# A change to a kernel

A Trainium2 kernel in raw Bass. Each change is traced through the code before it is run; then its result is given, and at the end why.

## The inputs

From the reference program:

~~~python
D_MODEL = 1024
BATCH = 1
SEQ = 512
DEPTH = 1
S5_WIDTH = D_MODEL // 2
S5_GROUP = 16
S5_GROUPS = S5_WIDTH // S5_GROUP
S5_STATE = 64
DT_MIN = 1e-3
DT_MAX = 1e-1
RET_HEADS = 4
RET_DK = D_MODEL // 8
RET_DV = 2 * RET_DK
RET_QK_WIDTH = RET_HEADS * RET_DK
RET_V_WIDTH = RET_HEADS * RET_DV
RET_CHUNK = 128
ROPE_BASE = 10000.0
N_EXPERTS = 32
TOP_K = 4
D_FF = D_MODEL
SWIGLU_ALPHA = 1.702
SWIGLU_LIMIT = 7.0
MOE_BLOCK = 128
NORM_EPS = 1e-5
IN_WIDTH = S5_WIDTH + 2 * RET_QK_WIDTH + 2 * RET_V_WIDTH + 2 * D_MODEL
SPLIT_POINTS = (
    S5_WIDTH,
    S5_WIDTH + RET_QK_WIDTH,
    S5_WIDTH + 2 * RET_QK_WIDTH,
    S5_WIDTH + 2 * RET_QK_WIDTH + RET_V_WIDTH,
    S5_WIDTH + 2 * RET_QK_WIDTH + 2 * RET_V_WIDTH,
    S5_WIDTH + 2 * RET_QK_WIDTH + 2 * RET_V_WIDTH + D_MODEL,
)
kernel_name = "hybrid_s5_retention_gated_moe"
F32 = jnp.float32
~~~

The reference program's inputs, by name, type and shape:

~~~text
x: float32 [1, 512, 1024]
positions: int32 [1, 512]
norm_mix_g: float32 [1, 1024]
w_in: float32 [1, 1024, 5632]
s5_lambda_re: float32 [1, 32, 64]
s5_lambda_im: float32 [1, 32, 64]
s5_log_dt: float32 [1, 32]
s5_b_re: float32 [1, 32, 64, 16]
s5_b_im: float32 [1, 32, 64, 16]
s5_c_re: float32 [1, 32, 16, 64]
s5_c_im: float32 [1, 32, 16, 64]
s5_d: float32 [1, 512]
s5_w_glu: float32 [1, 512, 512]
s5_b_glu: float32 [1, 512]
ret_gn_g: float32 [1, 1024]
w_branch_s5: float32 [1, 512, 1024]
w_branch_ret: float32 [1, 1024, 1024]
w_out: float32 [1, 1024, 1024]
norm_ffn_g: float32 [1, 1024]
router_w: float32 [1, 1024, 32]
router_b: float32 [1, 32]
expert_w1: float32 [1, 32, 1024, 2048]
expert_b1: float32 [1, 32, 2048]
expert_w2: float32 [1, 32, 1024, 1024]
expert_b2: float32 [1, 32, 1024]
norm_final_g: float32 [1024]
~~~

## The kernel

This version passes the check below. Parts that the changes do not touch are left out, as marked.

~~~python
from contextlib import ExitStack
import numpy as np
import concourse.bass as bass
from concourse import mybir
F32 = mybir.dt.float32
BF16 = mybir.dt.bfloat16
F32R = mybir.dt.float32r
I32 = mybir.dt.int32
U32 = mybir.dt.uint32
ALU = mybir.AluOpType
ACT = mybir.ActivationFunctionType
AX = mybir.AxisListType
P = 128
D = 1024
SEQ = 512
NT = SEQ // P
KD = D // P
S5W = 512
GRP = 16
NG = S5W // GRP
NS = 64
GP = NG // 2
BT = P // GRP
NB = SEQ // BT
HEADS, DK, DV = 4, 128, 256
E, TOPK, DFF = 32, 4, 1024
FT = DFF // P
NA = SEQ * TOPK
EPS = 1e-5
LIMIT, SIG_ALPHA = 7.0, 1.702
CH = 2048
CW = CH // KD
C_U, C_Q, C_K, C_V, C_G, C_GA, C_GB = 0, 2, 4, 6, 10, 14, 18
C_GLU, C_BRET, C_BS5, C_OUT = 22, 23, 27, 29
N_TRUNK = 33
RING = 12
T_SLOTS = (0, 1, 5)
T_HI = (2, 3)
EXPERT_0 = 4
W2C = 4
EC = FT + W2C
N_ITEMS = E + NA // P
AHEAD = 3
N_HI = 4
POOL_SPLITS = (3, 6, 9)
ID_LO = 16
NO_SLOT = 1 << 13
PAR = {}
# ... lines 49 to 53 left out
N_PAR = _at
CST = {}
# ... lines 56 to 61 left out
N_CST = _at
TWO_PI = 2 * np.pi
# ... lines 64 to 66 left out
PI_IN = 3.1415925
ROUND = 1.5 * 2 ** 23
JOBS = []
def _jobs(name, n, engine):
    JOBS.extend((f"{name}{i}", engine) for i in range(n))
# ... lines 72 to 101 left out
LAST_USE = [f"{name}{i}" for name, ids in (
    ("u", (1, 3)), ("q", (1, 3)), ("k", (1, 3)), ("v", (1, 3, 5, 7)), ("g", (1, 3, 5, 7)), ("ga", (1, 3, 5, 7)),
    ("gb", (1, 3, 5, 7)), ("z", (3,)), ("yb", (1, 3, 5, 7)), ("ya", (3, 7)), ("wo", (1, 3, 5, 7))) for i in ids]
JOB = {name: n for n, (name, _) in enumerate(JOBS)}
FIRST_LOADS = ((0, "z3"), (6, "z3"), (2, "yb7"), (3, "yb7"), (7, "ya7"), (8, "wo3"), (9, "wo5"), (11, "wo5"),
               (1, "wo7"), (4, "wo7"), (5, "wo7"), (10, "wo7"))
EMPTIED = []
# ... lines 109 to 112 left out
def build(nc, x, pos, wt, we, par, s5bc, b1, b2, rw, g_ffn, g_fin, cst, dmask, out):
    h2_dram = nc.dram_tensor("h2_rows", (SEQ, D), F32).ap()
    y_dram = nc.dram_tensor("y_rows", (NA, D), F32).ap()
    with ExitStack() as ctx:
        place = {}
        def sb(name, shape, dt=F32):
            return ctx.enter_context(nc.sbuf_tensor(name, shape, dt))
        def large(name, floats):
            t = sb(name, [P, floats])
            place[name] = nc.sbuf_base - 4 * floats
            return t
        def rounded(name, where, start, *shape):
            return nc.alloc_sbuf_tensor_at(name, [P, *shape], F32R, offset=place[where] + 4 * start)
        def sem(name):
            return ctx.enter_context(nc.semaphore(name))
        bank = [ctx.enter_context(nc.psum_tensor(f"bank{i}", [P, 512], F32)) for i in range(8)]
        ring = large("ring", RING * CH)[:, :].rearrange("p (s n) -> p s n", s=RING)
        big = [large(f"big{i}", 4096) for i in range(6)]
# ... lines 131 to 133 left out
        def prm(name, i=None, n=1):
            a, w = PAR[name]
            return par_s[:, a:a + w] if i is None else par_s[:, a + i:a + i + n]
        def con(name):
            a, w = CST[name]
            return cst_s[:, a:a + w]
# ... lines 140 to 142 left out
        w_lo = [rounded(f"w_lo{i}", "ring", i * CH, CH)[:, :] for i in range(RING)]
# ... lines 144 to 161 left out
        x2 = big[0][:, :].rearrange("p (i d) -> p i d", i=NT)
        h2 = big[1][:, :].rearrange("p (i d) -> p i d", i=NT)
        h2T = big[2][:, :].rearrange("p (k t) -> p k t", k=KD)
        s5a = ring[:, 6:8, :].rearrange("p a b -> p (a b)")
        s5b = ring[:, 8:10, :].rearrange("p a b -> p (a b)")
        pbr = s5a[:, 0:2048].rearrange("p (g m c) -> p g m c", g=GP, m=BT)
        pbi = s5a[:, 2048:4096].rearrange("p (g m c) -> p g m c", g=GP, m=BT)
# ... lines 169 to 173 left out
        m0r = big[5][:, :].rearrange("p (r n) -> p r n", r=BT)
        ub = ring[:, 10, :].rearrange("p (g j) -> p g j", g=NG)
        xr = ring[:, 11, 0:1024].rearrange("p (g j) -> p g j", g=GP)
        xi = ring[:, 11, 1024:2048].rearrange("p (g j) -> p g j", g=GP)
        ujr = big[5][:, :].rearrange("p (g r c) -> p g r c", g=NG, r=BT)
        sc1 = big[5][:, 0:1024].rearrange("p (g j) -> p g j", g=GP)
# ... lines 180 to 182 left out
        zg = big[5][:, 2048:4096].rearrange("p (k t) -> p k t", k=4)
        z_hi, z_lo = (rounded(f"z_{n}", "ring", i * CH, 4, SEQ) for n, i in (("hi", 4), ("lo", 10)))
        zg_hi, zg_lo = rounded("zg_hi", "ring", 11 * CH, 4, SEQ), rounded("zg_lo", "big5", 2048, 4, SEQ)
        k7 = ring[:, 4, 0:512]
        s5in = ring[:, 4, 512:1536].rearrange("p (a n) -> p a n", a=4)
        s5p = ring[:, 4, 1536:1536 + 24 * GP].rearrange("p (a n) -> p a n", a=24)
        bb = sb("bb", [P, 2, GP * GRP])
        xe, ye = big[1][:, 0:D], big[1][:, D:2 * D]
        b1_hl = rounded("b1_hl", "big1", 2048, 2 * DFF)[:, :]
        x_hi, x_lo = (rounded(f"x_{n}", "big2", i * D, KD, P) for i, n in enumerate(("hi", "lo")))
        b1_raw = big[2][:, 2048:4096]
        w_hi = [rounded(f"w_hi{i}", f"big{3 + i // 2}", (i % 2) * CH, CH)[:, :] for i in range(N_HI)]
        g_t, l_t, sg_t, gs_t, a_t = (big[5][:, 2 * i * P:2 * (i + 1) * P].rearrange("p (b t) -> p b t", b=2)
                                     for i in range(5))
        a_hi, a_lo = (rounded(f"a_{n}", "big5", (10 + i * FT) * P, FT, P) for i, n in enumerate(("hi", "lo")))
        pick = rounded("pick", "big5", (10 + 2 * FT) * P, P)[:, :]
        yk = [big[i][:, :].rearrange("p (k d) -> p k d", k=TOPK) for i in (1, 2)]
        flat_u = uT[:, :, :].rearrange("p c t -> p (c t)")
        gvec = flat_u[:, 0:D]
        b2_s = flat_u[0:E, D:2 * D]
        ss = sb("ss", [P, 4 * NT])
        stat = sb("stat", [P, NT, 8])
        mv = sb("mv", [P, NT, 4])
        rw_s = sb("rw_s", [P, KD, E])
        at = [0]
        def tmp_tile(rows, *shape):
            n = int(np.prod(shape))
            ap = big[5][0:rows, at[0]:at[0] + n]
            at[0] += n
            names = "abc"[:len(shape)]
            if len(shape) == 1:
                return ap
            return ap.rearrange(f"p ({' '.join(names)}) -> p {' '.join(names)}", **dict(zip(names, shape)))
        lg, cum, hot, gte = (tmp_tile(P, NT, E) for _ in range(4))
        lgT = tmp_tile(E, SEQ)
        before_sum = tmp_tile(P, NT + 1, E)
        oneh, wrk = (tmp_tile(P, NT, TOPK, E) for _ in range(2))
        n_of, n_blocks, end_a, end_b, first = (tmp_tile(P, E) for _ in range(5))
        slot_hi, slot_lo = tmp_tile(P, N_ITEMS + 1), tmp_tile(P, N_ITEMS + 1)
# ... lines 222 to 229 left out
        gTs = big[5][0:E, 4096 - SEQ:4096]
        top_v = sb("top_v", [P, NT, 8])
        top_i = sb("top_i", [P, NT, 8], U32)
        top_f = sb("top_f", [P, NT, 8])
        gate = sb("gate", [P, NT, TOPK])
        negm = sb("negm", [P, NT])
        gsum = sb("gsum", [P, 2 * NT])
# ... lines 237 to 243 left out
        bank_full = sem("bank_full")
        act_emptied, dve_emptied = sem("act_emptied"), sem("dve_emptied")
        act_chain, dve_chain, pool_chain = sem("act_chain"), sem("dve_chain"), sem("pool_chain")
        x_in, x_in2 = [sem(f"x_in{i}") for i in range(NT)], [sem(f"x_again{i}") for i in range(NT)]
# ... lines 248 to 259 left out
        gn_var, gn_std = sem("gn_var"), sem("gn_std")
        h2_ready, h2_out = sem("h2_ready"), sem("h2_out")
        top_ready, gate_exp = sem("top_ready"), sem("gate_exp")
        hot_ready, gte_ready = sem("hot_ready"), sem("gte_ready")
        lgT_ready, digits_ready = sem("lgT_ready"), sem("digits_ready")
        moved = sem("moved")
        get_ready, put_ready = sem("get_ready"), sem("put_ready")
        index_seen = sem("index_seen")
        ye_free = sem("ye_free")
        xe_zero = sem("xe_zero")
        b1_zero, b1_in, b1_ready = sem("b1_zero"), sem("b1_in"), sem("b1_ready")
        pick_ready = sem("pick_ready")
        w_rounded, w_split, w_split_p = sem("w_rounded"), sem("w_split"), sem("w_split_p")
        x_full, x_rounded, x_split = sem("x_full"), sem("x_rounded"), sem("x_split")
        gu_full, gu_empty = sem("gu_full"), sem("gu_empty")
        glu_ready, sg_ready, gs_ready, act_ready = sem("glu_ready"), sem("sig_ready"), sem("gs_ready"), sem("act_ready")
        a_full, a_rounded, a_split = sem("a_full"), sem("a_rounded"), sem("a_split")
        y_full, y_empty = sem("y_full"), sem("y_empty")
        angles, den_ready, neg_c, tab_ready = sem("angles"), sem("den_ready"), sem("neg_c"), sem("tab_ready")
        yk_in = [sem("yk_in0"), sem("yk_in1")]
        summed, fsq, frstd, fin_ready, out_done = sem("summed"), sem("fsq"), sem("frstd"), sem("fin_ready"), sem("out_done")
        dumped = sem("dumped")
        EMPT = {"A": act_emptied, "V": dve_emptied}
        def full(name):
            return bank_full, JOB[name] + 1
        def emptied(name):
            e, n = EMPTIED[JOB[name]]
            return EMPT[e], n
        def t_slot(n):
            return T_SLOTS[n % len(T_SLOTS)]
        def used(i, c):
            return (gu_full, i * FT + (c + 1)) if c < FT else (y_full, i * W2C + (c - FT + 1 + W2C))
        def item_chunk(i, c):
            slot = (EXPERT_0 + c) % RING
            before = sum(1 for n in range(N_TRUNK) if t_slot(n) == slot)
            return slot, (landed[slot], i * 16 + 16 * (before + 1))
        def split(i, c):
            if c in POOL_SPLITS:
                return w_split_p, i * len(POOL_SPLITS) + (POOL_SPLITS.index(c) + 1)
            return w_split, i * (EC - len(POOL_SPLITS)) + (1 + sum(1 for n in range(c) if n not in POOL_SPLITS))
        def bk(name):
            return bank[JOB[name] % 8]
        def bc(ap, n):
            return ap.unsqueeze(2).to_broadcast([ap.shape[0], ap.shape[1], n])
        block = ctx.enter_context(nc.Block())
        @block.sync
        def _(sp):
            sp.dma_start(cst_s[:, :], cst).then_inc(cst_in, 16)
            sp.wait_ge(x_in[NT - 1], 16)
            for n in range(N_TRUNK):
                if n >= len(T_SLOTS):
                    sp.wait_ge(*full(LAST_USE[n - len(T_SLOTS)]))
                sp.dma_start(ring[:, t_slot(n), :], wt[n]).then_inc(landed[t_slot(n)], 16)
                if n == 1:
                    sp.dma_start(decay, dmask).then_inc(dec_in, 16)
            for c, last in FIRST_LOADS:
                sp.wait_ge(*full(last))
                slot = item_chunk(0, c)[0]
                sp.dma_start(ring[:, slot, :], we[0, c]).then_inc(landed[slot], 16)
            sp.wait_ge(tab_ready, 1)
            def load(i, chunks):
                e = sp.value_load(item_e[0:1, bass.ds(i, 1)], min_val=0, max_val=E - 1)
                for c in chunks:
                    slot = item_chunk(i, c)[0]
                    sp.wait_ge(*used(i - 1, c))
                    sp.dma_start(ring[:, slot, :], we[bass.ds(e, 1), c].rearrange("o p n -> (o p) n"))\
                        .then_inc(landed[slot], 16)
            def item(i):
                load(i, range(AHEAD, EC))
                load(i + 1, range(AHEAD))
            load(1, range(AHEAD))
            with sp.Fori(1, E) as i:
                item(i)
            n = sp.value_load(item_e[0:1, N_ITEMS + 1:N_ITEMS + 2], min_val=E, max_val=N_ITEMS)
            with sp.If(n > E):
                with sp.Fori(E, N_ITEMS) as i:
                    with sp.If(i < n):
                        item(i)
                    sp.nop()
            sp.nop()
            sp.wait_ge(y_full, n * W2C + W2C)
            sp.wait_ge(moved, n * 32 + 16)
            for i in range(NT):
                if i >= 2:
                    sp.wait_ge(summed, i - 1)
                sp.dma_start(yk[i % 2], y_dram.rearrange("(i p k) d -> i p k d", i=NT, p=P)[i])\
                    .then_inc(yk_in[i % 2], 16)
            for i in range(NT):
                sp.wait_ge(fin_ready, i + 1)
                sp.dma_start(out[i * P:(i + 1) * P, :], x2[:, i, :]).then_inc(out_done, 16)
            sp.wait_ge(out_done, 16 * NT)
        @block.gpsimd
        def _(pool):
            n_chain = [0]
            def step(ins):
                n_chain[0] += 1
                ins.then_inc(pool_chain, 1)
                pool.wait_ge(pool_chain, n_chain[0])
            TT = pool.tensor_tensor
# ... lines 359 to 361 left out
            def row_rstd(i):
                step(pool.tensor_scalar(rs[:, i:i + 1], ss[:, i:i + 1], 1.0 / D, EPS, ALU.mult, ALU.add))
                return TT(rs[:, i:i + 1], rs[:, i:i + 1], mhalf[:, 0:1], ALU.pow)
# ... lines 365 to 392 left out
            def cmul(dr, di, ar, ai, br, bi):
                ar, ai = bc(ar, GRP), bc(ai, GRP)
                step(TT(t_a, br, ar, ALU.mult))
                step(TT(t_b, bi, ai, ALU.mult))
                step(TT(dr, t_a, t_b, ALU.subtract))
                step(TT(t_a, bi, ar, ALU.mult))
                step(TT(t_b, br, ai, ALU.mult))
                return TT(di, t_a, t_b, ALU.add)
# ... lines 401 to 410 left out
            def square():
                step(TT(pr(T1), pr(A8R), pr(A8R), ALU.mult))
                step(TT(pr(T2), pr(A8I), pr(A8I), ALU.mult))
                step(TT(pr(KR), pr(A8R), pr(A8I), ALU.mult))
                step(TT(pr(A8R), pr(T1), pr(T2), ALU.subtract))
                step(TT(pr(A8I), pr(KR), pr(KR), ALU.add))
# ... lines 417 to 439 left out
            while d < NB:
# ... lines 441 to 448 left out
                step(TT(t2, fr, ai, ALU.mult))
                step(TT(s1, s1, t1, ALU.subtract))
                step(TT(s2, s2, t2, ALU.add))
                step(TT(tr, tr, s1, ALU.add))
                last = TT(ti, ti, s2, ALU.add)
                d *= 2
                if d < NB:
                    step(last)
                    square()
            last.then_inc(scan_done, 1)
            for i in range(NT):
                pool.wait_ge(squares, NT + i + 1)
                row_rstd(i).then_inc(rstd_ready, 1)
            pool.wait_ge(*full("lg0"))
            pool.memset(b1_raw, 0.0).then_inc(b1_zero, 1)
            pool.wait_ge(h2_out, 16 * NT)
            pool.memset(xe, 0.0).then_inc(xe_zero, 1)
            pool.wait_ge(xe_zero, 1)
            pool.wait_ge(tab_ready, 1)
            token_bound, assign_bound = pool.to_reg(SEQ - 1), pool.to_reg(NA - 1)
            def gather(i):
                pool.tensor_copy(get_1[:, :], get_i[:, bass.ds(i, 1)]).then_inc(get_ready, 1)
                pool.wait_ge(get_ready, i + 1)
                pool.sem_inc(index_seen, 1)
                pool.indirect_dma_start(xe, None, h2_dram, bass.IndirectOffsetOnAxis(get_1[:, 0:1], 0),
                                        bounds_check=token_bound, oob_is_err=False).then_inc(moved, 16)
            def scatter(i):
                pool.tensor_copy(put_1[:, :], put_i[:, bass.ds(i, 1)]).then_inc(put_ready, 1)
                pool.wait_ge(put_ready, i + 1)
                pool.wait_ge(y_empty, i * W2C + (W2C + 2))
                pool.sem_inc(index_seen, 1)
                pool.indirect_dma_start(y_dram, bass.IndirectOffsetOnAxis(put_1[:, 0:1], 0), ye, None,
                                        bounds_check=assign_bound, oob_is_err=False).then_inc(moved, 16)
            def split_chunk(i, c):
                pool.wait_ge(w_rounded, i * EC + (c + 1))
                slot = item_chunk(i, c)[0]
                TT(w_lo[slot], ring[:, slot, :], w_hi[c % N_HI].bitcast(F32), ALU.subtract).then_inc(w_split_p, 1)
            def item(i):
                split_chunk(i, POOL_SPLITS[0])
                pool.wait_ge(moved, i * 32 + 16)
                pool.sem_inc(ye_free, 1)
                pool.wait_ge(x_full, i * 2 + 2)
                gather(i + 1)
                for c in POOL_SPLITS[1:]:
                    split_chunk(i, c)
                scatter(i)
            gather(0)
# ... lines 496 to 508 left out
        def _(act):
            n_chain = [0]
            def step(ins):
                n_chain[0] += 1
                ins.then_inc(act_chain, 1)
                act.wait_ge(act_chain, n_chain[0])
# ... lines 515 to 517 left out
            act.dma_start(par_s[:, :], par).then_inc(par_in, 16)
            act.dma_start(ring[:, 4, 512:1536], s5bc).then_inc(par_in, 16)
            act.dma_start(pos_i, pos.partition_broadcast(P)).then_inc(pos_in, 16)
            act.dma_start(rw_s[:, :, :], rw).then_inc(moe_in, 16)
            for i in range(NT):
                act.wait_ge(x_in[i], 16)
                act.activation(big[0][:, i * D:(i + 1) * D], xn[:, i, :], ACT.Square,
                               accum_out=ss[:, i:i + 1]).then_inc(squares, 1)
            def round_chunk_t(n):
                act.wait_ge(landed[t_slot(n)], 16 * (n // len(T_SLOTS) + 1))
                if n >= len(T_HI):
                    act.wait_ge(*full(LAST_USE[n - len(T_HI)]))
                act.activation(t_hi[n % 2], ring[:, t_slot(n), :], ACT.Copy).then_inc(t_rounded, 1)
            round_chunk_t(0)
            act.wait_ge(par_in, 32)
# ... lines 533 to 538 left out
            pr = lambda i: s5p[:, i, :]
            act.activation(pr(0), prm("log_dt"), ACT.Exp).then_inc(s5_act, 1)
            act.wait_ge(s5_pool, 1)
            act.activation(pr(2), pr(8), ACT.Exp).then_inc(s5_act, 1)
            act.wait_ge(angles, 1)
            act.activation(pr(3), pr(15), ACT.Sin).then_inc(s5_act, 1)
# ... lines 545 to 548 left out
            for c in range(4):
                act.wait_ge(*full(f"u{c}"))
                act.activation(uT[:, c, :], bk(f"u{c}")[:, :], ACT.Copy).then_inc(act_emptied, 1)
                if c % 2:
                    round_chunk_t(C_U + c // 2 + 2)
            for r in range(BT):
                act.wait_ge(*full(f"ua{r}"))
                act.activation(ujr[0:NB, :, r, :], bk(f"ua{r}")[0:NB, :].rearrange("p (g c) -> p g c", g=NG),
                               ACT.Copy).then_inc(act_emptied, 1)
            for n in range(C_Q + 2, C_V + 2):
                round_chunk_t(n)
            for i in range(8):
                dst = (hTr, hTi)[i // 4]
                act.wait_ge(*full(f"hT{i}"))
                act.activation(dst[:, 4 * (i % 4):4 * (i % 4) + 4, :].rearrange("p g n -> p (g n)"),
                               bk(f"hT{i}")[:, :], ACT.Copy).then_inc(act_emptied, 1)
            act.wait_ge(*emptied("k3"))
            for c in range(4):
                for i in range(2):
                    act.wait_ge(*full(f"v{2 * c + i}"))
                    act.activation(vt[:, 2 * i:2 * i + 2, c * CW:(c + 1) * CW],
                                   bk(f"v{2 * c + i}")[:, :].rearrange("p (a n) -> p a n", a=2),
                                   ACT.Copy).then_inc(act_emptied, 1)
                round_chunk_t(C_V + c + 2)
            for h in range(HEADS):
                act.wait_ge(gn_var, h + 1)
                act.activation(mv[:, :, 2], mv[:, :, 1], ACT.Sqrt).then_inc(gn_std, 1)
            for k in range(KD):
                act.wait_ge(*full(f"g{k}"))
                act.activation(gs[:, k, :], bk(f"g{k}")[:, :], ACT.Silu).then_inc(act_emptied, 1)
                if k % 2:
                    round_chunk_t(C_G + k // 2 + 2)
            for k in range(KD):
                act.wait_ge(*full(f"ga{k}"))
                act.activation(siga[:, k, :], bk(f"ga{k}")[:, :], ACT.Sigmoid).then_inc(act_emptied, 1)
                if k % 2:
                    round_chunk_t(C_GA + k // 2 + 2)
            for r in range(BT):
                act.wait_ge(*full(f"yc{r}"))
                act.activation(yjr[0:NB, :, 64 * r:64 * r + 64],
                               bk(f"yc{r}")[0:NB, :].rearrange("p (g r c) -> p r g c", g=4, r=BT),
                               ACT.Copy).then_inc(act_emptied, 1)
            act.wait_ge(*emptied("yd3"))
            act.dma_start(b2_s, b2).then_inc(moe_in, 16)
            act.dma_start(gvec, g_ffn.partition_broadcast(P)).then_inc(gf_in, 16)
            step(act.activation(zT[:, :, :], zT[:, :, :], ACT.Gelu_apprx_tanh))
            act.activation(z_hi[:, :, :], zT[:, :, :], ACT.Copy).then_inc(z_rounded, 1)
            act.wait_ge(*emptied("rT7"))
            for h in range(2):
                act.activation(gs_hi[:, 4 * h:4 * h + 4, :], gs[:, 4 * h:4 * h + 4, :], ACT.Copy)\
                    .then_inc(gated_rounded, 1)
            for k in range(KD):
                act.wait_ge(*full(f"gb{k}"))
                act.activation(sigb[:, k, :], bk(f"gb{k}")[:, :], ACT.Sigmoid).then_inc(act_emptied, 1)
                if k % 2:
                    round_chunk_t(C_GB + k // 2 + 2)
            for c in range(4):
                act.wait_ge(*full(f"z{c}"))
                act.activation(zg[:, c, :], bk(f"z{c}")[:, :], ACT.Sigmoid,
                               bias=prm("b_glu", c)).then_inc(act_emptied, 1)
            round_chunk_t(C_GLU + 2)
            act.wait_ge(*full("gb7"))
            for i in range(NT):
                act.dma_start(x2[:, i, :], xt[i]).then_inc(x_in2[i], 16)
            for c in range(4):
                round_chunk_t(C_BRET + c + 2)
            for k in range(KD):
                act.wait_ge(*emptied(f"ya{k}"))
                act.activation(mg_hi[:, k, :], mg[:, k, :], ACT.Copy).then_inc(mg_rounded, 1)
                if k % 4 == 3:
                    round_chunk_t(C_BS5 + k // 4 + 2)
            for c in range(2):
                round_chunk_t(C_OUT + c + 2)
            for i in range(NT):
                act.wait_ge(*emptied(f"wo{6 + i // 2}"))
                act.activation(h2[:, i, :], x2[:, i, :], ACT.Square,
                               accum_out=ss[:, i:i + 1]).then_inc(squares, 1)
            for k in range(KD):
                act.wait_ge(*full(f"h2T{k}"))
                act.activation(h2T[:, k, :], bk(f"h2T{k}")[:, :], ACT.Copy).then_inc(act_emptied, 1)
            act.wait_ge(*full("lc0"))
            act.activation(lgT, bk("lc0")[0:E, :], ACT.Copy).then_inc(act_emptied, 1)
            act.wait_ge(top_ready, 1)
            for i in range(NT):
                act.activation(gate[:, i, :], top_v[:, i, 0:TOPK], ACT.Exp, bias=negm[:, i:i + 1],
                               accum_out=gsum[:, i:i + 1]).then_inc(gate_exp, 1)
            act.wait_ge(h2_ready, NT)
            act.dma_start(gvec, g_fin.partition_broadcast(P)).then_inc(gfin_in, 16)
            for i in range(NT):
                act.dma_start(h2_dram[i * P:(i + 1) * P, :], h2[:, i, :]).then_inc(h2_out, 16)
            act.wait_ge(b1_zero, 1)
            for half in range(2):
                act.dma_start(b1_raw[half * E:(half + 1) * E, :], b1).then_inc(b1_in, 16)
            def round_chunk(i, c):
                slot, arrived = item_chunk(i, c)
                act.wait_ge(*arrived)
                act.activation(w_hi[c % N_HI], ring[:, slot, :], ACT.Copy).then_inc(w_rounded, 1)
            def round_rows(i):
                for h in range(2):
                    act.wait_ge(x_full, i * 2 + (h + 1))
                    act.activation(x_hi[:, 4 * h:4 * h + 4, :].rearrange("p k t -> p (k t)"), bank[4 + h][:, :],
                                   ACT.Copy).then_inc(x_rounded, 1)
            def round_tile(i, j):
                act.wait_ge(a_full, i * FT + (j + 1))
                act.activation(a_hi[:, j, :], bank[2 + j % 2][:, 0:P], ACT.Copy).then_inc(a_rounded, 1)
            def item(i):
                for s in range(EC):
                    if 1 <= s <= FT:
                        j = s - 1
# ... lines 658 to 665 left out
                    if s > FT:
                        results(i, s - FT - 1)
                    c = s + AHEAD
                    if c < EC:
                        act.wait_ge(*(used(i, c - N_HI) if c >= N_HI else used(i - 1, c - N_HI + EC)))
                        round_chunk(i, c)
                    else:
                        act.wait_ge(*used(i, c - N_HI))
                        round_chunk(i + 1, c - EC)
                results(i, W2C - 1)
            def results(i, c):
                if c == 0:
                    act.wait_ge(ye_free, i + 1)
                act.wait_ge(y_full, i * W2C + (c + 1 + W2C))
                act.activation(ye[:, c * CW:(c + 1) * CW], bank[6 + c % 2][:, 0:CW], ACT.Copy).then_inc(y_empty, 1)
            act.sem_inc(y_empty, 2)
            act.wait_ge(*full("wo7"))
            for c in range(AHEAD):
                round_chunk(0, c)
            act.wait_ge(tab_ready, 1)
            round_rows(0)
            n = act.value_load(item_e[0:1, N_ITEMS + 1:N_ITEMS + 2], min_val=E, max_val=N_ITEMS)
            with act.Fori(0, E) as i:
                item(i)
            with act.If(n > E):
                with act.Fori(E, N_ITEMS) as i:
                    with act.If(i < n):
                        item(i)
                    act.nop()
            act.nop()
            for i in range(NT):
                act.wait_ge(summed, i + 1)
                act.activation(big[3][:, i * D:(i + 1) * D], x2[:, i, :], ACT.Square,
                               accum_out=ss[:, i:i + 1]).then_inc(fsq, 1)
        @block.vector
        def _(dve):
            n_chain = [0]
            def step(ins):
                n_chain[0] += 1
                ins.then_inc(dve_chain, 1)
                dve.wait_ge(dve_chain, n_chain[0])
            TT, TS, STT = dve.tensor_tensor, dve.tensor_scalar, dve.scalar_tensor_tensor
            rs = ss[:, NT:2 * NT]
            def split_chunk_t(n):
                dve.wait_ge(t_rounded, n + 1)
                TT(w_lo[t_slot(n)], ring[:, t_slot(n), :], t_hi[n % 2].bitcast(F32), ALU.subtract)\
                    .then_inc(t_split, 1)
            for i in range(NT):
                dve.wait_ge(rstd_ready, i + 1)
                TS(xn[:, i, :], xn[:, i, :], rs[:, i:i + 1], None, ALU.mult).then_inc(xn_ready, 1)
            def reduce_angle(r, c, tk):
                step(TS(tk, r, 1.0 / TWO_PI, ROUND, ALU.mult, ALU.add))
                step(TS(tk, tk, ROUND, None, ALU.subtract))
                for part in (PI_1, PI_2, PI_3):
                    step(STT(r, tk, -part, r, ALU.mult, ALU.add))
                step(TS(r, r, PI_IN, -PI_IN, ALU.min, ALU.max))
                step(TS(tk, r, -1.0, None, ALU.mult))
                step(TT(tk, tk, r, ALU.max))
                return TS(c, tk, -1.0, float(np.float32(np.pi / 2)), ALU.mult, ALU.add)
            split_chunk_t(0)
            for k in range(KD):
                dve.wait_ge(h_rounded, k + 1)
                STT(h_lo[:, k, :], bk(f"xT{k}")[:, :], prm("norm_mix", k), h_hi[:, k, :].bitcast(F32),
                    ALU.mult, ALU.subtract).then_inc(dve_emptied, 1)
            split_chunk_t(1)
            pr = lambda i: s5p[:, i, :]
# ... lines 732 to 749 left out
            H = DK // 2
# ... lines 751 to 820 left out
            dve.wait_ge(z_rounded, 1)
            TT(z_lo[:, :, :], zT[:, :, :], z_hi[:, :, :].bitcast(F32), ALU.subtract).then_inc(z_split, 1)
            for h in range(2):
                dve.wait_ge(gated_rounded, h + 1)
                v = slice(4 * h, 4 * h + 4)
                TT(gs_lo[:, v, :], gs[:, v, :], gs_hi[:, v, :].bitcast(F32), ALU.subtract).then_inc(gated_split, 1)
            for n in range(C_GB + 2, C_GLU + 2):
                split_chunk_t(n)
            for c in range(4):
                dve.wait_ge(*emptied(f"z{c}"))
                step(TT(zg[:, c, :], zg[:, c, :], zT[:, c, :], ALU.mult))
                step(dve.tensor_copy(zg_hi[:, c, :], zg[:, c, :]))
                TT(zg_lo[:, c, :], zg[:, c, :], zg_hi[:, c, :].bitcast(F32), ALU.subtract).then_inc(zg_split, 1)
            split_chunk_t(C_GLU + 2)
            for k in range(KD):
# ... lines 836 to 839 left out
            def split_merged(k):
                dve.wait_ge(mg_rounded, k + 1)
                TT(mg_lo[:, k, :], mg[:, k, :], mg_hi[:, k, :].bitcast(F32), ALU.subtract).then_inc(mg_split, 1)
            for k in range(KD):
                dve.wait_ge(*full(f"ya{k}"))
# ... lines 845 to 853 left out
            for n in range(8):
                c, m = n // 2, n % 2
                dve.wait_ge(*full(f"wo{n}"))
                dst = x2[:, 2 * m:2 * m + 2, c * CW:(c + 1) * CW]
                TT(dst, bk(f"wo{n}")[:, :].rearrange("p (a n) -> p a n", a=2), dst,
                   ALU.add).then_inc(dve_emptied, 1)
                if n in (1, 3):
                    split_chunk_t(C_OUT + n // 2 + 2)
            dve.wait_ge(gf_in, 16)
            for i in range(NT):
                dve.wait_ge(rstd_ready, NT + i + 1)
                STT(h2[:, i, :], x2[:, i, :], rs[:, i:i + 1], gvec[:, :], ALU.mult, ALU.mult)\
                    .then_inc(h2_ready, 1)
            dve.wait_ge(*full("lg0"))
            TT(lg[:, :, :], bk("lg0")[:, 0:NT * E].rearrange("p (i e) -> p i e", i=NT),
               prm("router_b").unsqueeze(1).to_broadcast([P, NT, E]), ALU.add).then_inc(dve_emptied, 1)
            dve.wait_ge(*emptied("lg0"))
            for i in range(NT):
                step(dve.max(top_v[:, i, :], lg[:, i, :]))
            for i in range(NT):
                last = dve.max_index(top_i[:, i, :], top_v[:, i, :], lg[:, i, :])
            step(last)
            TS(negm[:, :], top_v[:, :, 0], -1.0, None, ALU.mult).then_inc(top_ready, 1)
            step(dve.tensor_copy(top_f[:, :, :], top_i[:, :, :]))
            topb = top_f[:, :, 0:TOPK].unsqueeze(3).to_broadcast([P, NT, TOPK, E])
            eid = con("expert_id").unsqueeze(1).unsqueeze(1).to_broadcast([P, NT, TOPK, E])
            step(TT(oneh[:, :, :, :], topb, eid, ALU.is_equal))
            over_k = lambda ap: ap.rearrange("p i k e -> p i e k")
# ... lines 882 to 894 left out
            for k in range(2, NT):
                step(STT(n_blocks, n_of, float(k * P), n_blocks, ALU.is_gt, ALU.add))
            src, dst, d = n_blocks, end_a, 1
            while d < E:
# ... lines 899 to 913 left out
            NC, NI = NA // P, N_ITEMS + 1
# ... lines 915 to 933 left out
            TS(get_i[:, :], put_i[:, :], 2, None, ALU.arith_shift_right)
            dve.tensor_copy(item_e[:, :], item_f[:, :]).then_inc(dve_emptied, 1)
            dve.wait_ge(*emptied("tb0"))
            dve.sem_inc(tab_ready, 1)
            dve.wait_ge(gate_exp, NT)
            step(dve.reciprocal(gsum[:, NT:2 * NT], gsum[:, 0:NT]))
            step(TT(gate[:, :, :], gate[:, :, :], bc(gsum[:, NT:2 * NT], TOPK), ALU.mult))
            step(TT(wrk[:, :, :, :], oneh[:, :, :, :],
                    gate[:, :, :].unsqueeze(3).to_broadcast([P, NT, TOPK, E]), ALU.mult))
            dve.tensor_reduce(gte[:, :, :], over_k(wrk[:, :, :, :]), AX.X, ALU.add).then_inc(gte_ready, 1)
            dve.wait_ge(*full("gT0"))
            dve.tensor_copy(gTs[:, :], bk("gT0")[0:E, :]).then_inc(dve_emptied, 1)
            dve.wait_ge(b1_in, 32)
            dve.wait_ge(h2_out, 16 * NT)
            step(dve.tensor_copy(b1_hl, b1_raw))
            TT(b1_hl[E:2 * E, :], b1_raw[E:2 * E, :], b1_hl[E:2 * E, :].bitcast(F32), ALU.subtract)\
                .then_inc(b1_ready, 1)
            def split_chunk(i, c):
                dve.wait_ge(w_rounded, i * EC + (c + 1))
                slot = item_chunk(i, c)[0]
                TT(w_lo[slot], ring[:, slot, :], w_hi[c % N_HI].bitcast(F32), ALU.subtract).then_inc(w_split, 1)
            for c in range(AHEAD - 1):
                split_chunk(0, c)
            dve.sem_inc(gu_empty, 2)
            def split_rows(i):
                for h in range(2):
                    dve.wait_ge(x_rounded, i * 2 + (h + 1))
                    hi, lo = (v[:, 4 * h:4 * h + 4, :].rearrange("p k t -> p (k t)") for v in (x_hi, x_lo))
                    TT(lo, bank[4 + h][:, :], hi.bitcast(F32), ALU.subtract).then_inc(x_split, 1)
            def split_tile(i, j):
                dve.wait_ge(a_rounded, i * FT + (j + 1))
                TT(a_lo[:, j, :], bank[2 + j % 2][:, 0:P], a_hi[:, j, :].bitcast(F32),
                   ALU.subtract).then_inc(a_split, 1)
            def pick_bias(i):
                e = dve.value_load(item_e[0:1, bass.ds(i, 1)], min_val=0, max_val=E - 1)
                dve.tensor_copy(pick, con("pick")[:, bass.ds(e, 1)].to_broadcast([P, P])).then_inc(pick_ready, 1)
            def item(i):
                for s in range(EC):
                    if 1 <= s <= FT:
                        j = s - 1
# ... lines 974 to 984 left out
                        dve.wait_ge(gs_ready, i * FT + (j + 1))
                        STT(a_t[:, b, :], l_t[:, b, :], 1.0, gs_t[:, b, :], ALU.add, ALU.mult)\
                            .then_inc(act_ready, 1)
                    if s == FT:
                        pick_bias(i + 1)
                        split_rows(i + 1)
                        split_tile(i, FT - 1)
                    c = s + AHEAD - 1
                    if c % EC not in POOL_SPLITS:
                        split_chunk(*((i, c) if c < EC else (i + 1, c - EC)))
            pick_bias(0)
            split_rows(0)
# ... lines 997 to 1000 left out
                with dve.Fori(E, N_ITEMS) as i:
                    with dve.If(i < n):
                        item(i)
                    dve.nop()
            dve.nop()
            for n in range(8):
                i, m = n // 2, n % 2
                dve.wait_ge(*full(f"b2{n}"))
                dst = x2[:, i, m * 512:(m + 1) * 512]
                TT(dst, bk(f"b2{n}")[:, :], dst, ALU.add).then_inc(dve_emptied, 1)
            dve.wait_ge(*emptied("b27"))
            for i in range(NT):
                dve.wait_ge(yk_in[i % 2], 16 * (i // 2 + 1))
                for k in range(TOPK):
                    last = STT(x2[:, i, :], yk[i % 2][:, k, :], gate[:, i, k:k + 1], x2[:, i, :],
                               ALU.mult, ALU.add)
                    if k < TOPK - 1:
                        step(last)
                last.then_inc(summed, 1)
            dve.wait_ge(gfin_in, 16)
            for i in range(NT):
                dve.wait_ge(frstd, i + 1)
                STT(x2[:, i, :], x2[:, i, :], rs[:, i:i + 1], gvec[:, :], ALU.mult, ALU.mult)\
                    .then_inc(fin_ready, 1)
        @block.tensor
        def _(pe):
            MM, TR = pe.matmul, pe.transpose
            def start(name):
                n = JOB[name]
                if n >= 8:
                    e, v = EMPTIED[n - 8]
                    pe.wait_ge(EMPT[e], v)
                return bank[n % 8]
            def chunk(n, k=KD):
                pe.wait_ge(t_split, n + 1)
                return [w.rearrange("p (k n) -> p k n", k=k) for w in (t_hi[n % 2], w_lo[t_slot(n)])]
            def channel_major(name, c0, rhs, k_tiles, first):
                r_hi, r_lo = rhs
# ... lines 1039 to 1192 left out
            last.then_inc(bank_full, 1)
            pe.wait_ge(*emptied("lc0"))
            b = start("lg0")
            for i in range(NT):
# ... lines 1197 to 1205 left out
            NC, NI = NA // P, N_ITEMS + 1
# ... lines 1207 to 1215 left out
            pe.wait_ge(tab_ready, 1)
            pe.wait_ge(b1_ready, 1)
            pe.sem_inc(y_full, W2C)
            def rows(moves):
                pe.wait_ge(moved, moves)
                for h in range(2):
                    for k in range(4):
                        last = TR(bank[4 + h][:, k * P:(k + 1) * P], xe[:, (4 * h + k) * P:(4 * h + k + 1) * P], ident)
                    last.then_inc(x_full, 1)
            def products(dst, hi, lo, slot, c, k_tiles, ready=None, started=False):
                w_l = w_lo[slot].rearrange("p (k n) -> p k n", k=k_tiles)
                w_h = w_hi[c % N_HI].rearrange("p (k n) -> p k n", k=k_tiles)
                for k in range(k_tiles):
                    if ready and ready(k):
                        pe.wait_ge(*ready(k))
                    for n, (a, w) in enumerate(((hi, w_h), (hi, w_l), (lo, w_h))):
                        last = MM(dst, a[:, k, :], w[:, k, :], start=(k == 0 and n == 0 and not started),
                                  stop=(k == k_tiles - 1 and n == 2))
                return last
            def transpose_tile(i, j):
                pe.wait_ge(act_ready, i * FT + (j + 1))
                if j >= 2:
                    pe.wait_ge(a_split, i * FT + (j - 1))
                TR(bank[2 + j % 2][:, 0:P], a_t[:, j % 2, :], ident).then_inc(a_full, 1)
            def item(i):
                for j in range(FT):
# ... lines 1242 to 1248 left out
                    pe.wait_ge(*split(i, j))
                    products(dst, x_hi, x_lo, item_chunk(i, j)[0], j, KD, started=True).then_inc(gu_full, 1)
                    if j > 0:
                        transpose_tile(i, j - 1)
# ... lines 1253 to 1276 left out
_INPUTS = ("x", "pos", "wt", "we", "par", "s5bc", "b1", "b2", "rw", "g_ffn", "g_fin", "cst", "dmask")
# ... lines 1278 to 1294 left out
def kernel(x, positions, norm_mix_g, w_in, s5_lambda_re, s5_lambda_im, s5_log_dt, s5_b_re, s5_b_im,
# ... lines 1296 to 1300 left out
    def chunks(w):
        w = f(w)
        k = w.shape[0] // P
        return w.reshape(k, P, -1, CH // k).transpose(2, 1, 0, 3).reshape(-1, P, CH)
    def cols(v):
        return f(v).reshape(-1, P).T
    def states(v):
        v = f(v).reshape(GP, 2 * NS, -1)
        return v.transpose(1, 0, 2).reshape(P, -1)
# ... lines 1310 to 1330 left out
    for n in _INPUTS:
        a = np.ascontiguousarray(arrays[n])
        ins[n] = a
        aps.append(nc.dram_tensor(n, a.shape, mybir.dt.from_np(a.dtype), kind="ExternalInput").ap())
    out = nc.dram_tensor("out", (SEQ, D), F32, kind="ExternalOutput").ap()
# ... lines 1336 to 1339 left out
~~~

## The check

Each version is built for the chip and then run in the instruction-level simulator with its race detector on. The run must end, and the outputs must be finite and agree with the reference within bounds. A version can fail by a data race, a semaphore race, a deadlock, NaN or inf, wrong values, a read of memory that it has not written, or a refusal by the build. The simulator fills memory that was never written with NaN and refuses most reads of bytes that still belong to an earlier tile.

## Change 1, to the kernel above

~~~diff
--- before.py
+++ after.py
@@ -196,7 +196,7 @@
                                      for i in range(5))
         a_hi, a_lo = (rounded(f"a_{n}", "big5", (10 + i * FT) * P, FT, P) for i, n in enumerate(("hi", "lo")))
         pick = rounded("pick", "big5", (10 + 2 * FT) * P, P)[:, :]
-        yk = [big[i][:, :].rearrange("p (k d) -> p k d", k=TOPK) for i in (1, 2)]
+        yk = [big[i][:, :].rearrange("p (k d) -> p k d", k=TOPK) for i in (1, 2, 3, 4)]
         flat_u = uT[:, :, :].rearrange("p c t -> p (c t)")
         gvec = flat_u[:, 0:D]
         b2_s = flat_u[0:E, D:2 * D]
@@ -276,7 +276,7 @@
         a_full, a_rounded, a_split = sem("a_full"), sem("a_rounded"), sem("a_split")
         y_full, y_empty = sem("y_full"), sem("y_empty")
         angles, den_ready, neg_c, tab_ready = sem("angles"), sem("den_ready"), sem("neg_c"), sem("tab_ready")
-        yk_in = [sem("yk_in0"), sem("yk_in1")]
+        yk_in = [sem(f"yk_in{i}") for i in range(2 * NT)]
         summed, fsq, frstd, fin_ready, out_done = sem("summed"), sem("fsq"), sem("frstd"), sem("fin_ready"), sem("out_done")
         dumped = sem("dumped")
         EMPT = {"A": act_emptied, "V": dve_emptied}
@@ -339,11 +339,11 @@
             sp.nop()
             sp.wait_ge(y_full, n * W2C + W2C)
             sp.wait_ge(moved, n * 32 + 16)
-            for i in range(NT):
-                if i >= 2:
-                    sp.wait_ge(summed, i - 1)
-                sp.dma_start(yk[i % 2], y_dram.rearrange("(i p k) d -> i p k d", i=NT, p=P)[i])\
-                    .then_inc(yk_in[i % 2], 16)
+            y_rows = y_dram.rearrange("(i p k) d -> i p k d", i=NT, p=P)
+            for i in range(NT):
+                for h in range(2):
+                    sp.dma_start(yk[i][:, 2 * h:2 * h + 2, :], y_rows[i, :, 2 * h:2 * h + 2, :])\
+                        .then_inc(yk_in[2 * i + h], 16)
             for i in range(NT):
                 sp.wait_ge(fin_ready, i + 1)
                 sp.dma_start(out[i * P:(i + 1) * P, :], x2[:, i, :]).then_inc(out_done, 16)
@@ -459,11 +459,17 @@
             for i in range(NT):
                 pool.wait_ge(squares, NT + i + 1)
                 row_rstd(i).then_inc(rstd_ready, 1)
-            pool.wait_ge(*full("lg0"))
+            pool.wait_ge(*full("lc0"))
             pool.memset(b1_raw, 0.0).then_inc(b1_zero, 1)
             pool.wait_ge(h2_out, 16 * NT)
             pool.memset(xe, 0.0).then_inc(xe_zero, 1)
             pool.wait_ge(xe_zero, 1)
+            pool.wait_ge(b1_in, 32)
+            pool.wait_ge(h2_out, 16 * NT)
+            step(pool.tensor_copy(b1_hl, b1_raw))
+            TT(b1_hl[E:2 * E, :], b1_raw[E:2 * E, :], b1_hl[E:2 * E, :].bitcast(F32), ALU.subtract)\
+                .then_inc(b1_ready, 1)
+            pool.wait_ge(b1_ready, 1)
             pool.wait_ge(tab_ready, 1)
             token_bound, assign_bound = pool.to_reg(SEQ - 1), pool.to_reg(NA - 1)
             def gather(i):
@@ -623,15 +629,15 @@
                 act.wait_ge(*emptied(f"wo{6 + i // 2}"))
                 act.activation(h2[:, i, :], x2[:, i, :], ACT.Square,
                                accum_out=ss[:, i:i + 1]).then_inc(squares, 1)
+            def round_chunk(i, c):
+                slot, arrived = item_chunk(i, c)
+                act.wait_ge(*arrived)
+                act.activation(w_hi[c % N_HI], ring[:, slot, :], ACT.Copy).then_inc(w_rounded, 1)
+            act.wait_ge(*full("wo7"))
+            round_chunk(0, 0)
             for k in range(KD):
                 act.wait_ge(*full(f"h2T{k}"))
                 act.activation(h2T[:, k, :], bk(f"h2T{k}")[:, :], ACT.Copy).then_inc(act_emptied, 1)
-            act.wait_ge(*full("lc0"))
-            act.activation(lgT, bk("lc0")[0:E, :], ACT.Copy).then_inc(act_emptied, 1)
-            act.wait_ge(top_ready, 1)
-            for i in range(NT):
-                act.activation(gate[:, i, :], top_v[:, i, 0:TOPK], ACT.Exp, bias=negm[:, i:i + 1],
-                               accum_out=gsum[:, i:i + 1]).then_inc(gate_exp, 1)
             act.wait_ge(h2_ready, NT)
             act.dma_start(gvec, g_fin.partition_broadcast(P)).then_inc(gfin_in, 16)
             for i in range(NT):
@@ -639,10 +645,14 @@
             act.wait_ge(b1_zero, 1)
             for half in range(2):
                 act.dma_start(b1_raw[half * E:(half + 1) * E, :], b1).then_inc(b1_in, 16)
-            def round_chunk(i, c):
-                slot, arrived = item_chunk(i, c)
-                act.wait_ge(*arrived)
-                act.activation(w_hi[c % N_HI], ring[:, slot, :], ACT.Copy).then_inc(w_rounded, 1)
+            round_chunk(0, 1)
+            act.wait_ge(*full("lc0"))
+            act.activation(lgT, bk("lc0")[0:E, :], ACT.Copy).then_inc(act_emptied, 1)
+            round_chunk(0, 2)
+            act.wait_ge(top_ready, 1)
+            for i in range(NT):
+                act.activation(gate[:, i, :], top_v[:, i, 0:TOPK], ACT.Exp, bias=negm[:, i:i + 1],
+                               accum_out=gsum[:, i:i + 1]).then_inc(gate_exp, 1)
             def round_rows(i):
                 for h in range(2):
                     act.wait_ge(x_full, i * 2 + (h + 1))
@@ -679,9 +689,6 @@
                 act.wait_ge(y_full, i * W2C + (c + 1 + W2C))
                 act.activation(ye[:, c * CW:(c + 1) * CW], bank[6 + c % 2][:, 0:CW], ACT.Copy).then_inc(y_empty, 1)
             act.sem_inc(y_empty, 2)
-            act.wait_ge(*full("wo7"))
-            for c in range(AHEAD):
-                round_chunk(0, c)
             act.wait_ge(tab_ready, 1)
             round_rows(0)
             n = act.value_load(item_e[0:1, N_ITEMS + 1:N_ITEMS + 2], min_val=E, max_val=N_ITEMS)
@@ -695,7 +702,7 @@
             act.nop()
             for i in range(NT):
                 act.wait_ge(summed, i + 1)
-                act.activation(big[3][:, i * D:(i + 1) * D], x2[:, i, :], ACT.Square,
+                act.activation(big[5][:, 0:D], x2[:, i, :], ACT.Square,
                                accum_out=ss[:, i:i + 1]).then_inc(fsq, 1)
         @block.vector
         def _(dve):
@@ -864,6 +871,12 @@
                 dve.wait_ge(rstd_ready, NT + i + 1)
                 STT(h2[:, i, :], x2[:, i, :], rs[:, i:i + 1], gvec[:, :], ALU.mult, ALU.mult)\
                     .then_inc(h2_ready, 1)
+            def split_chunk(i, c):
+                dve.wait_ge(w_rounded, i * EC + (c + 1))
+                slot = item_chunk(i, c)[0]
+                TT(w_lo[slot], ring[:, slot, :], w_hi[c % N_HI].bitcast(F32), ALU.subtract).then_inc(w_split, 1)
+            for c in range(AHEAD - 1):
+                split_chunk(0, c)
             dve.wait_ge(*full("lg0"))
             TT(lg[:, :, :], bk("lg0")[:, 0:NT * E].rearrange("p (i e) -> p i e", i=NT),
                prm("router_b").unsqueeze(1).to_broadcast([P, NT, E]), ALU.add).then_inc(dve_emptied, 1)
@@ -943,17 +956,6 @@
             dve.tensor_reduce(gte[:, :, :], over_k(wrk[:, :, :, :]), AX.X, ALU.add).then_inc(gte_ready, 1)
             dve.wait_ge(*full("gT0"))
             dve.tensor_copy(gTs[:, :], bk("gT0")[0:E, :]).then_inc(dve_emptied, 1)
-            dve.wait_ge(b1_in, 32)
-            dve.wait_ge(h2_out, 16 * NT)
-            step(dve.tensor_copy(b1_hl, b1_raw))
-            TT(b1_hl[E:2 * E, :], b1_raw[E:2 * E, :], b1_hl[E:2 * E, :].bitcast(F32), ALU.subtract)\
-                .then_inc(b1_ready, 1)
-            def split_chunk(i, c):
-                dve.wait_ge(w_rounded, i * EC + (c + 1))
-                slot = item_chunk(i, c)[0]
-                TT(w_lo[slot], ring[:, slot, :], w_hi[c % N_HI].bitcast(F32), ALU.subtract).then_inc(w_split, 1)
-            for c in range(AHEAD - 1):
-                split_chunk(0, c)
             dve.sem_inc(gu_empty, 2)
             def split_rows(i):
                 for h in range(2):
@@ -1010,9 +1012,10 @@
                 TT(dst, bk(f"b2{n}")[:, :], dst, ALU.add).then_inc(dve_emptied, 1)
             dve.wait_ge(*emptied("b27"))
             for i in range(NT):
-                dve.wait_ge(yk_in[i % 2], 16 * (i // 2 + 1))
                 for k in range(TOPK):
-                    last = STT(x2[:, i, :], yk[i % 2][:, k, :], gate[:, i, k:k + 1], x2[:, i, :],
+                    if k % 2 == 0:
+                        dve.wait_ge(yk_in[2 * i + k // 2], 16)
+                    last = STT(x2[:, i, :], yk[i][:, k, :], gate[:, i, k:k + 1], x2[:, i, :],
                                ALU.mult, ALU.add)
                     if k < TOPK - 1:
                         step(last)
~~~

### Trace

1. Hunks in order.
- `yk` grows from `big[1..2]` to `big[1..4]`.
- `yk_in` grows from 2 to 8 semaphores.
- SP issues eight half-tile loads of `y_dram` and drops its `summed` waits.
- Pool waits `lc0` instead of `lg0` before zeroing `b1_raw`. It takes over the `b1_hl` copy, the subtract and `b1_ready`.
- ACT moves `round_chunk(0, 0..2)` earlier and `lgT` plus the gate exponentials later.
- The final `Square` scratch moves from `big[3]` slices to `big[5][:, 0:D]`.
- DVE moves `split_chunk(0, 0..1)` ahead of `lg0` and loses the b1 block with its `b1_in` and `h2_out` waits.
- The DVE combine waits `yk_in[2*i + k//2]` at 16 and reads `yk[i]`.

2. Half loads. Is every part of `yk[i]` awaited? h=0 covers k=0,1 and h=1 covers k=2,3. DVE waits `yk_in[2i]` at k=0 and `yk_in[2i+1]` at k=2. The last trip, i=3, uses semaphores 6 and 7, and `2 * NT` is 8. Each has one DMA in flight and is awaited at the full 16, so no increments mix. Shapes match at [128, 2, 1024]. Closed.

3. Early `b1_raw` memset. `b1_raw` is `big[2][:, 2048:4096]`, the upper half of `h2T`. Could PE still be reading it? Job `lc0` produces the [E, SEQ] logits that ACT copies to `lgT`, and PE waits `emptied("lc0")` before `lg0`. The matmul body is left out. The printed order fits `lc0` being the `h2T` consumer, and no fault shows.

4. Does the new ACT order make a cycle? ACT waits `b1_zero`, then issues the b1 DMAs, then runs `round_chunk(0, 1)`. Pool needs `lc0`, which needs the eight `h2T` evacuations, and ACT issues those before. DVE at `split_chunk(0, 1)` needs `w_rounded` 2, with `h2_ready` already signalled, so ACT is not held by DVE. Next come `lgT`, `lg0` and `top_ready`. Chunk 0 sits in slot 4, chunk 1 in slot 5 and chunk 2 in slot 6. All are loaded by SP under `FIRST_LOADS`, the latest after `wo7`. No cycle.

5. Early `w_hi` writes. `w_hi[0]` lies in `big[3]`, and the `full("wo7")` wait still precedes `round_chunk(0, 0)`. DVE's splits wait `w_rounded` 1 and 2. The increments of `w_rounded` and `w_split` keep their order. Nothing is lost.

6. Pool b1 block. Operands are all SBUF and the subtract starts at partition 32. Pool already writes F32R with `TT` in `split_chunk`. The copy is stepped before `TT` reads `b1_hl`. `b1_hl` is floats 2048..4095 of `big[1]`, apart from `xe`. `h2_out` is awaited before both writes. Data arrive after `b1_in` 32, and PE waits `b1_ready`.

7. What else did `b1_ready` carry? Formerly DVE raised it after copying `gT0` out of PSUM. Now PE may reach `rows`, writing `bank[4]` and `bank[5]`, with that copy unfinished. Banks 0 and 1 are guarded by `gu_empty`, which DVE raises after the copy. Whether `gT0` sits in bank 4 or 5 depends on the left-out job list, so this stays unproved.

8. Final `Square`. Columns 0..1023 of `big[5]` are disjoint from `gTs` at 3584..4095, and each trip waits `summed`. Four ACT writes now reuse the same bytes with no semaphore between them. ScalarE's queue is strict FIFO by the Trainium skill (TensorE page), and nobody reads the scratch. That page does not say that queue order alone settles completion of overlapping writes, so a small doubt remains.

9. New destinations `yk[2] = big[3]` and `yk[3] = big[4]`. These bytes are `w_hi[0..1]` and `w_hi[2..3]`. Who still touches them when SP issues? SP waits `y_full` at `n * W2C + W2C` and `moved` at `n * 32 + 16`. PE starts `y_full` at 4 and adds 4 per item, so the first wait covers PE's last product. Its reads of `w_hi` are finished.

10. ACT in the last item, i = n-1. At s=9, 10, 11, c is 12, 13, 14, so it runs `round_chunk(n, 0)`, `(n, 1)`, `(n, 2)`, writing `w_hi[0]`, `[1]`, `[2]` for an item that never runs. `results(i, 3)` follows on the same queue. It brings `y_empty` to 2 + 4n, the value `scatter(n-1)` waits for: (n-1)*4 + 6. The scatter brings `moved` to 16*(2n+1) = 32n + 16. ACT's writes therefore lie ahead of SP's loads through that chain.

11. DVE in the same item. `c = s + AHEAD - 1` gives 12 at s=10 and 13 at s=11. `c % EC` is 0 and 1, neither in (3, 6, 9), so DVE runs `split_chunk(n, 0)` and `split_chunk(n, 1)`. Each is `TT(w_lo[slot], ring[:, slot, :], w_hi[c % N_HI]...)`, reading `w_hi[0]` and `w_hi[1]`, the whole of `big[3]`. Does any edge lead from those reads to SP's load of `yk[2]`?

12. Candidates. `y_full`: PE's last products need `split(i, 8..11)`. Chunk 11 is split at s=9, before the two tail splits. `a_split` for tile 7 is raised at s=8, also earlier. `y_empty`: `results` waits only `ye_free` and `y_full`. `moved`: Pool waits `y_empty`, `x_full`, `w_rounded`, `moved`, `get_ready` and `put_ready` in the item, none of them raised by a tail split. The tail splits raise `w_split`, which only PE's item n would await through `split`. The left-out ACT lines run while `1 <= s <= FT`, before s=10. No printed chain contains these two reads.

13. Did the old code have this hole? Old loads went to `big[1]` and `big[2]` only. DVE's write of `x_lo` in `big[2]` occurs at s=8, before `a_split` of tile 7, which feeds PE's products and hence `y_full`. The old ACT scratch in `big[3]` followed `summed`, which DVE raises after its tail splits. The old form was covered.

14. Is it masked in the new form? The `summed` waits are gone, so SP queues `yk[2]` directly behind four earlier half loads. Those move 1 MiB each at `y_dram` order, which gives time but no order. DVE's own wait on `yk_in` protects only its later reads of `yk`. The write into `big[3]` and the split reads remain unordered for every n.

15. Weighing. The missing edge between `sp.dma_start(yk[2]...)` and DVE's `split_chunk(n, 0)` and `(n, 1)` is present on every run, since the tail splits always execute. The `gT0` bank question in step 7 would also be a race and would come earlier, but it rests on unseen lines. No deadlock, build refusal or unwritten read was found. The forecast is a data race on `big[3]`.

Verdict before the run: it fails with a data race (chance of passing: 13 in 100).

### Result

The version failed with a data race.

~~~text
RaceCondition: Single-core race (core 0)
WRITE(big3) without proper synchronization with prior op READ(w_hi0_76) which is DVE instruction #1987, but this WRITE is only synchronized with DVE instructions through #1986. The current op is SDMA packets on HWDGE queue of SP (qSPDynamicHW) engines 0,1,2,3,4,5,6,7,8,9,10,11,12,13,14,15 (#426 on engine 0).
Prior Instruction I-2635 : DVE TensorTensor wait:S[w_rounded]>=R[DVE_tmp_2632] out=[dt.float32r@w_lo4_57_set:[[2048, 128], [1, 2048]]] in=[dt.float32@ring_set+8192:[[24576, 128], [1, 2048]], dt.float32@w_hi0_76_set:[[2048, 128], [1, 2048]]] op=AluOpType.subtract  update:S[w_split]++1
Current Instruction I-519 :  SP DMACopy out=[dt.float32@big3_set:[[4096, 128], [1, 2048]]] in=[dt.float32@y_rows_set+1048576:[[4096, 128], [1, 2048]]] queue=qSPDynamicHW mode=Copy oob_is_err=True cce_op=AluOpType.bypass single_packet=False ant_dge_precooked=True  update:S[yk_in4]+=16
~~~

## Trying a fix

Steps 11 and 12 found it. DVE #1987 (`w_lo4`, `w_hi0`) is `split_chunk(n, 0)`; SP's I-519, with `yk_in4` and source offset 1048576, is `yk[2]`, h=0. SP needs `w_split` at 9n + 2, covering both tail splits; waiting at i=2 leaves earlier loads free.

~~~diff
--- before.py
+++ after.py
@@ -342,4 +342,6 @@
             y_rows = y_dram.rearrange("(i p k) d -> i p k d", i=NT, p=P)
             for i in range(NT):
+                if i == 2:
+                    sp.wait_ge(*split(n, 1))
                 for h in range(2):
                     sp.dma_start(yk[i][:, 2 * h:2 * h + 2, :], y_rows[i, :, 2 * h:2 * h + 2, :])\
~~~

DVE raises `w_split` twice before its loop and nine times per item, so 9n + 2 arrives exactly with `split_chunk(n, 1)`, before DVE waits for any `yk_in`. No cycle forms. ACT's tail writes and PE's reads of `w_hi` were already ordered before the loads. The remaining risk is the final `Square`, whose four ACT writes share one scratch without a semaphore; the first fault may have hidden it. Chance of passing: 84 in 100.

The patched version failed with a data race.

~~~text
RaceCondition: Single-core race (core 0)
WRITE(big5) without proper synchronization with prior op WRITE(big5) which is Activation instruction #1263, but this WRITE is only synchronized with Activation instructions through #1262.
Prior Instruction I-1829 : ACT Activation wait:S[summed]>=1 out=[dt.float32@big5_set:[[4096, 128], [1, 1024]], dt.float32@ss_set:[[16, 128], [1, 1]]] in=[dt.float32@big0_set:[[4096, 128], [1, 1024]], 0, 1, 0] func=ActivationFunctionType.Square  update:S[fsq]++1
Current Instruction I-1831 : ACT Activation wait:S[summed]>=2 out=[dt.float32@big5_set:[[4096, 128], [1, 1024]], dt.float32@ss_set+1:[[16, 128], [1, 1]]] in=[dt.float32@big0_set+1024:[[4096, 128], [1, 1024]], 0, 1, 0] func=ActivationFunctionType.Square  update:S[fsq]++1
~~~

### A second try, on top of the first

The run shows that the `big3` race is gone and that a second fault it hid now shows. Change 1 replaced the slice `big[3][:, i * D:(i + 1) * D]` with `big[5][:, 0:D]`, so four ACT `Square` instructions write the same 1024 floats. I-1829 (ACT #1263, i=0) raises `fsq`; I-1831 (i=1) waits only `summed` at 2. DVE raises that after its own combine, without waiting for ACT's first write, so the second overwrite is ordered only behind ACT #1262. Queue order did not settle completion, the doubt left in step 8. A repair can make each trip wait for the previous one's completion. `fsq` already counts it: trip i waits for i. Restoring four slices would also do, but would touch 3072 more columns of `big5`, some likely used by left-out lines.

~~~diff
--- before.py
+++ after.py
@@ -705,4 +705,6 @@
             for i in range(NT):
                 act.wait_ge(summed, i + 1)
+                if i > 0:
+                    act.wait_ge(fsq, i)
                 act.activation(big[5][:, 0:D], x2[:, i, :], ACT.Square,
                                accum_out=ss[:, i:i + 1]).then_inc(fsq, 1)
~~~

Trip i now starts its write after the i earlier squares have raised `fsq`, so all three overlapping pairs are ordered. The waited increments come from ACT instructions already issued, so no cycle forms, and each later increment follows the wait. The values and `ss` columns are untouched. What remains is the tail: the last `rstd`, the final scaling and the output stores, which change 1 left alone. Chance of passing: 92 in 100.

The patched version passed the check.

The patched version passes and was not run on a chip. Both waits give real order and cure the two reported races, keeping all of change 1. They hold back all four half loads of `yk[2]` and `yk[3]` until `split_chunk(n, 1)` is done, though `yk[3]` shares no bytes with the tail splits, and they end any overlap of successive `Square` writes. No printed line reads the `Square` scratch, so the second wait orders writes whose result is dead. "all three overlapping pairs" is wrong: four writes to the same bytes make six pairs, all now ordered. "some likely used by left-out lines" is a guess.

## Why change 1 failed

A DMA write needs a semaphore path from every earlier read or write of its bytes by another engine; the first message shows that rule for a read. The second shows another: two ACT writes to the same bytes need a wait that covers the first one's completion, or an explicit drain, between them. It does not hold for every engine: the matmuls in `products` write one `dst` repeatedly with no wait for each other's completion.

Before change 1 the loads used only `big[1]` and `big[2]`, and the scratch was four separate slices of `big[3]`, written after `summed`.

On a chip the early load could spoil only what the tail splits read. Their results go to `w_lo` slots for item n, which never runs, so by the printed code the output is unharmed (not run).

The trace in hindsight. The forecast of a data race on `big[3]` was right. Steps 11 and 12 decided it. The tail counts recompute: ACT c = 12, 13, 14; DVE c = 12, 13; `y_empty` 4n + 2; `moved` 32n + 16. The trace did not add that the tail splits' results are dead. Steps 3 and 7 rested on left-out lines; the patched version keeps that `b1_ready` order and the early `lc0` memset, so the check finds no fault there, and the chip stays open. Step 7 is also wrong to take `gu_empty` as a guard on banks 0 and 1: after change 1 `dve.sem_inc(gu_empty, 2)` follows the `gTs` copy with no wait on it, and by the Trainium skill (PSUM page) a sequencer increment does not signal that an engine instruction has completed. Whether another wait covers the copy depends on left-out lines. Step 8's small doubt was the second fault: the run after the first repair reported it. Step 15 did not carry that doubt into its weighing.

To carry over. When a buffer is reused after a software-pipelined loop, list the prefetch work that the last trip does for an item that never runs, and check that the new writer waits for each engine's part of it. Treat scratch that nobody reads as a buffer too: the check wants repeated ACT writes to it ordered.
